# A change to a kernel

A Trainium2 kernel in raw Bass. Each change is traced through the code before it is run; then its result is given, and at the end why.

## The inputs

From the reference program:

~~~python
D_MODEL = 1024
BATCH = 1
SEQ = 512
DEPTH = 1
HEAD_DIM = 64
HEADS_PER_GROUP = D_MODEL // 2 // HEAD_DIM
ATTN_PATTERN = ((128, 1), (512, 4), (2048, 16))
N_ATTN_GROUPS = len(ATTN_PATTERN)
ATTN_WIDTH = HEADS_PER_GROUP * HEAD_DIM
QKV_GROUP_WIDTH = N_ATTN_GROUPS * ATTN_WIDTH
BLK = 128
SSM_WIDTH = D_MODEL // 2
SSM_GROUP = 16
SSM_GROUPS = SSM_WIDTH // SSM_GROUP
SSM_STATE = 64
DT_MIN = 1e-3
DT_MAX = 1e-1
D_FF = ((8 * D_MODEL + 3 * 256 - 1) // (3 * 256)) * 256
EPS = 1e-6
IN_COLS = 3 * QKV_GROUP_WIDTH + SSM_WIDTH + 2 * D_MODEL
SPLIT_POINTS = (QKV_GROUP_WIDTH, 2 * QKV_GROUP_WIDTH, 3 * QKV_GROUP_WIDTH,
                3 * QKV_GROUP_WIDTH + SSM_WIDTH, 3 * QKV_GROUP_WIDTH + SSM_WIDTH + D_MODEL)
kernel_name = "hybrid_gated_dilated_attn_s5_swiglu"
_drawn_inputs = setup_inputs
def setup_inputs(seed: int = 0) -> dict:
    key = jax.random.key(seed)
    ks = jax.random.split(key, 24)
    f32 = jnp.float32
    def normal(k, shape, scale):
        return jax.random.normal(k, shape, f32) * scale
    n_idx = jnp.arange(SSM_STATE, dtype=f32)
    return {
        "x": normal(ks[0], (BATCH, SEQ, D_MODEL), 1.0),
        "g_mix": 1.0 + normal(ks[1], (DEPTH, D_MODEL), 0.02),
        "w_in": normal(ks[2], (DEPTH, D_MODEL, IN_COLS), D_MODEL ** -0.5),
        "g_q": 1.0 + normal(ks[3], (DEPTH, HEAD_DIM), 0.02),
        "g_k": 1.0 + normal(ks[4], (DEPTH, HEAD_DIM), 0.02),
        "w_attn_proj": normal(ks[5], (DEPTH, ATTN_WIDTH, D_MODEL), ATTN_WIDTH ** -0.5),
        "lambda_re": -0.5 + normal(ks[6], (DEPTH, SSM_GROUPS, SSM_STATE), 0.01),
        "lambda_im": math.pi * n_idx + normal(ks[7], (DEPTH, SSM_GROUPS, SSM_STATE), 0.01),
        "log_dt": jax.random.uniform(ks[8], (DEPTH, SSM_GROUPS), f32, math.log(DT_MIN), math.log(DT_MAX)),
        "b_re": normal(ks[9], (DEPTH, SSM_GROUPS, SSM_STATE, SSM_GROUP), (2 * SSM_GROUP) ** -0.5),
        "b_im": normal(ks[10], (DEPTH, SSM_GROUPS, SSM_STATE, SSM_GROUP), (2 * SSM_GROUP) ** -0.5),
        "c_re": normal(ks[11], (DEPTH, SSM_GROUPS, SSM_GROUP, SSM_STATE), (2 * SSM_STATE) ** -0.5),
        "c_im": normal(ks[12], (DEPTH, SSM_GROUPS, SSM_GROUP, SSM_STATE), (2 * SSM_STATE) ** -0.5),
        "d_skip": normal(ks[13], (DEPTH, SSM_WIDTH), 1.0),
        "w_glu_a": normal(ks[14], (DEPTH, SSM_WIDTH, D_MODEL), SSM_WIDTH ** -0.5),
        "w_glu_b": normal(ks[15], (DEPTH, SSM_WIDTH, D_MODEL), SSM_WIDTH ** -0.5),
        "w_out": normal(ks[16], (DEPTH, D_MODEL, D_MODEL), D_MODEL ** -0.5),
        "g_ffn": 1.0 + normal(ks[17], (DEPTH, D_MODEL), 0.02),
        "w_ffn_gate": normal(ks[18], (DEPTH, D_MODEL, D_FF), D_MODEL ** -0.5),
        "w_ffn_up": normal(ks[19], (DEPTH, D_MODEL, D_FF), D_MODEL ** -0.5),
        "w_ffn_down": normal(ks[20], (DEPTH, D_FF, D_MODEL), D_FF ** -0.5),
    }
def setup_inputs(seed=0):
    import zlib
    import numpy as np
    out = dict(_drawn_inputs(seed))
    spreads = {}
    factors = {'g_mix': 8.0,
     'g_q': 8.0,
     'g_k': 8.0,
     'lambda_re': 64.0,
     'lambda_im': 39.088,
     'log_dt': 39.408,
     'b_re': 55.128,
     'b_im': 56.256,
     'c_re': 55.448,
     'c_im': 55.392,
     'g_ffn': 3.942}
    for name, (base, spread) in spreads.items():
        noise = np.random.default_rng([zlib.crc32(name.encode()), seed]).standard_normal(out[name].shape)
        drawn = base * np.exp(spread * noise) if base else spread * noise
        out[name] = __import__('jax').numpy.asarray(drawn.astype(out[name].dtype))
    for name, factor in factors.items():
        out[name] = (out[name] * factor).astype(out[name].dtype)
    return out
~~~

## The kernel

This version passes the check below. Parts that the changes do not touch are left out, as marked.

~~~python
from contextlib import ExitStack
import numpy as np
import concourse.bass as bass
from concourse import mybir
F32 = mybir.dt.float32
F32R = mybir.dt.float32r
ALU = mybir.AluOpType
ACT = mybir.ActivationFunctionType
AX_X = mybir.AxisListType.X
P = 128
SEQ = 512
DM = 1024
TB = SEQ // P
KT = DM // P
HD = 64
NPAIR = 4
AW = 512
FF = 2816
FT = FF // P
FB = FF // 256
EPS = 1e-6
NG = 32
NPR = NG // 2
CH = 16
CL = 8
NC = SEQ // CL
# ... lines 27 to 36 stand in the diff
W_DOWN = W_FFN + 4 * FB
# ... lines 38 to 48 left out
def build(nc, t):
    with ExitStack() as ctx:
        sems = {}
        def sem(name):
            if name not in sems:
                sems[name] = ctx.enter_context(nc.semaphore(name))
            return sems[name]
# ... lines 56 to 63 left out
        ident = sb(ctx, "ident", [P, P])
# ... lines 65 to 73 left out
        minus_half = sb(ctx, "minus_half", [P, 1])
        ones = sb(ctx, "ones", [P, P])
        norm_row = sb(ctx, "norm_row", [P, TB])
        norm_all = sb(ctx, "norm_all", [P, SEQ])
        with nc.sbuf_tensor("early", [P, 34816], F32) as early:
            pass
        at = [0]
        def cut(arena, n, at=at):
            at[0] += n
            return arena[:, at[0] - n:at[0]]
        x_in_f = cut(early, TB * DM)
        zs = cut(early, 2 * TB * AW).rearrange("p (b m c) -> p b m c", b=2, m=TB)
# ... lines 86 to 92 left out
        ca = cut(early, 2 * NPR * (CL + 1) * CH).rearrange("p (r q k c) -> p r q k c", r=2, q=NPR, k=CL + 1)
        toep_f = cut(early, NG * CL * CH)
# ... lines 95 to 99 left out
        apw = cut(early, 2 * (CL + 1) * NPR).rearrange("p (r k q) -> p r k q", r=2, k=CL + 1)
        apn = cut(early, (CL + 1) * NPR).rearrange("p (k q) -> p k q", k=CL + 1)
# ... lines 102 to 108 stand in the diff
        w1T = x_in_f.rearrange("p (r q x) -> p r q x", r=2, q=NPR)
        aB = aB_f.rearrange("p (r q k c) -> p r q k c", r=2, q=NPR, k=CL)
        toep = toep_f.rearrange("p (g x) -> p g x", g=NG)
        rot = rot_f.rearrange("p (r q c) -> p r q c", r=2, q=NPR)
        uc = uc_f.rearrange("p (g c) -> p g c", g=NG)
        m8row = m8row_f.rearrange("p (q c) -> p q c", q=NPR)
# ... lines 115 to 121 stand in the diff
        LR, LI, DT, ZR, ANG, KQ, RR, DEN, SQ, RD, MAG, M8, SIN, S2, COS, NR, T1, T2, CR, CI, ER, EI, FR, FI = range(24)
        sv = [states[:, n, :] for n in range(24)]
        late_stack = ExitStack()
        yT_hi = sb(late_stack, "yT_hi", [P, 4, SEQ], F32R)
# ... lines 126 to 129 left out
        aT_hi = sb(late_stack, "aT_hi", [P, 4, SEQ], F32R)
        aT_lo = sb(late_stack, "aT_lo", [P, 4, SEQ], F32R)
# ... lines 132 to 147 left out
        a_raw = off(0, 2048).rearrange("p (m t) -> p m t", m=4)
        a_tmp = off(2048, 2048).rearrange("p (m t) -> p m t", m=4)
        shares = off(4096, 4096).rearrange("p (s n c) -> p s n c", s=2, n=TB)
        cmb = off(9728, 5 * 2 * 32).rearrange("p (x s n g) -> p x s n g", x=5, s=2, n=TB)
        sgb = off(13856, 2048).rearrange("p (m t) -> p m t", m=4)
        x1 = off(0, 4096).rearrange("p (n c) -> p n c", n=TB)
        xn2 = off(4096, 4096).rearrange("p (n c) -> p n c", n=TB)
        s_raw = off(8192, FT * SEQ).rearrange("p (m t) -> p m t", m=FT)
# ... lines 156 to 158 left out
        ps = ctx.enter_context(nc.psum_tensor("ps", [P, 8, 512], F32))
        z_d = nc.dram_tensor("z_d", (9, SEQ, AW), F32, kind="Internal").ap()
        u_d = nc.dram_tensor("u_d", (NG * CH, CL, NC), F32, kind="Internal").ap()
# ... lines 162 to 166 left out
        gemm_steps = sem("gemm_steps")
        act_evac, dve_evac = sem("act_evac"), sem("dve_evac")
        misc_act, misc_dve = sem("misc_act"), sem("misc_dve")
        params_in = sem("params_in")
        xt_loaded = [sem(f"xt_loaded{n}") for n in range(TB)]
# ... lines 172 to 177 stand in the diff
        sumsq_done, row_r_done, xn_done = sem("sumsq_done"), sem("row_r_done"), sem("xn_done")
        x_turned, hT_hi_done, hT_lo_done = sem("x_turned"), sem("hT_hi_done"), sem("hT_lo_done")
        u_stored, uc_loaded = sem("u_stored"), sem("uc_loaded")
        z_stored, z_sq, z_sum, z_scaled, z_step = sem("z_stored"), sem("z_sq"), sem("z_sum"), sem("z_scaled"), sem("z_step")
        w1_filled, kall_done, kall_out = sem("w1_filled"), sem("kall_done"), sem("kall_out")
# ... lines 183 to 189 left out
        cmb_dve, cmb_act, shares_done, shares_wide, shares_spread, spread_used, a_done, aT_hi_done, aT_lo_done = (
            sem("cmb_dve"), sem("cmb_act"), sem("shares_done"), sem("shares_wide"), sem("shares_spread"), sem("spread_used"), sem("a_done"),
            sem("aT_hi_done"), sem("aT_lo_done"))
        glu_done, mix_mul, mix_done, mix_hi_done, mix_lo_done = (
            sem("glu_done"), sem("mix_mul"), sem("mix_done"), sem("mix_hi_done"), sem("mix_lo_done"))
        x1_in = sem("x1_in")
        s_raw_done, s_hi_done, s_lo_done = sem("mid_done"), sem("mid_hi_done"), sem("mid_lo_done")
# ... lines 197 to 208 left out
        AE_U, DE_U = 0, 4
        AE_Z, DE_Z = AE_U + 18, DE_U + 18
        AE_G, DE_G = AE_Z + 16, DE_Z + 16
# ... lines 212 to 215 left out
        def wait_apart(eng, *waits):
            values = [eng.to_reg(value) for _, value in waits]
            eng.wait_ge(params_in, PARAMS)
            for (s, _), value in zip(waits, values):
                eng.wait_ge(s, value)
        def store_z(eng, sec, par):
            eng.dma_start(z_d[bass.ds(sec, 1)].rearrange("s (m p) c -> p (s m) c", p=P),
                          zs[:, bass.ds(par, 1)].rearrange("p b m c -> p (b m) c")).then_inc(z_stored, 16)
        TAB = {}
        ctx.enter_context(nc.allow_non_contiguous_dma(reason="small parameters"))
        block = ctx.enter_context(nc.Block())
        def in_cols(cc):
            return lambda j, h: t["w_in"][bass.ds((2 * j + h) * P, P), bass.ds(cc * 512, 512)]
# ... lines 229 to 231 left out
        def _(sp):
            def load(w, j, src, slot=None):
                if not (isinstance(w, int) and w < WRAW):
                    sp.wait_ge(w_lo_done, w - WRAW + 1)
                for h in range(2):
                    sp.dma_start(w_raw[:, j % WRAW, h * 512:(h + 1) * 512], src(j, h)).then_inc(raw_landed[j % WRAW], 16)
            sp.dma_start(small[:, 0:SMALL - 1], t["small"]).then_inc(gains_in, 16)
            for j in range(4):
                sp.dma_start(xt[:, 2 * j:2 * j + 2], t["xt"][:, 2 * j:2 * j + 2]).then_inc(xt_loaded[j], 16)
# ... lines 241 to 274 stand in the diff
                src = z_d[sec][:, bass.ds(i * P, P)]
# ... lines 276 to 282 left out
            def load_pair(i, sections):
                for s in sections:
                    load_rows(s, off(s * 512, 512), i, zt_qk_in if s < 4 else zt_k_in)
# ... lines 286 to 295 stand in the diff
                load(W_GATE + 4 * i, 0, in_cols(i + 10))
# ... lines 297 to 340 left out
        def _(pool):
            n_tab = [0]
            def tab(ins):
                n_tab[0] += 1
                ins.then_inc(pool_tab, 1)
                pool.wait_ge(pool_tab, n_tab[0])
# ... lines 347 to 361 left out
            for half in range(2):
# ... lines 363 to 365 left out
                tt(sq[:, at:at + 512], sq[:, at:at + 512], sq[:, at + 512:at + 1024], ALU.add)
            pool.tensor_tensor(sq[:, 0:512], sq[:, 0:512], sq[:, 2048:2560], ALU.add).then_inc(sq_sum, 1)
            tab(pool.memset(bb_f, 0.0))
# ... lines 369 to 378 stand in the diff
            tt(sv[COS], sv[S2], sv[S2], ALU.mult)
            tab(pool.tensor_scalar(sv[COS], sv[COS], -2.0, 1.0, ALU.mult, ALU.add))
# ... lines 381 to 391 left out
            tt(sv[T1], sv[T1], sv[T2], ALU.subtract)
# ... lines 393 to 408 stand in the diff
            cmul(ca[:, 0], ca[:, 1], for_k(apw[:, 0], CL + 1), for_k(apn, CL + 1),
                 for_c(ctr[:, 0], CL + 1), for_c(ctr[:, 1], CL + 1), tmp(CL + 1))
# ... lines 411 to 432 left out
            TAB["all"] = n_tab[0]
            pool.wait_ge(kall_out, 1)
# ... lines 435 to 440 stand in the diff
                n = (j + 1) * CH
                pool.dma_start(toep[j * CH:(j + 1) * CH, :, CL * CH - n:CL * CH], kg[:, :, 0:n]).then_inc(toep_in, 16)
# ... lines 443 to 469 left out
            def hi(w, j):
                act.wait_ge(raw_landed[j % WRAW], (w - j % WRAW) // WRAW * 32 + 32 if isinstance(w, int)
                            else 8 * (w - j % WRAW) + 32)
                if not (isinstance(w, int) and w < WSPL):
                    act.wait_ge(gemm_steps, 4 * w - 4)
                nc.scalar.activation(w_hi[:, j % WSPL], w_raw[:, j % WRAW], ACT.Copy).then_inc(w_hi_done, 1)
            return hi
        def subtracter(dve):
            def lo(w, j):
                dve.wait_ge(w_hi_done, w + 1)
                nc.vector.tensor_tensor(w_lo[:, j % WSPL], w_raw[:, j % WRAW], w_hi[:, j % WSPL].bitcast(F32),
                                        ALU.subtract).then_inc(w_lo_done, 1)
            return lo
        @block.scalar
        def _(act):
            hi = rounder(act)
            def evac(out, m, w_last, func=ACT.Copy):
                act.wait_ge(gemm_steps, 4 * w_last + m + 1)
                nc.scalar.activation(out, ps[:, m], func).then_inc(act_evac, 1)
            def evac_rows(out, m, w_last):
                act.wait_ge(gemm_steps, 4 * w_last + m + 1)
                nc.scalar.activation(out, ps[:, m], ACT.Copy, scale=norm_row[:, m:m + 1]).then_inc(act_evac, 1)
# ... lines 492 to 512 left out
            nc.scalar.activation(sv[M8], sv[ZR], ACT.Exp, scale=float(CL)).then_inc(act_tab, 1)
# ... lines 514 to 517 left out
# ... lines 518 to 541 stand in the diff
                    z_squares(c - 1)
                hi(w0 + 4 * c + 2, 2)
                hi(w0 + 4 * c + 3, 3)
                if not first:
# ... lines 546 to 564 stand in the diff
                nc.scalar.activation(w1T[:, f // 4, f % 4 * 4:f % 4 * 4 + 4].rearrange("p q x -> p (q x)"),
# ... lines 566 to 577 stand in the diff
                                     ).then_inc(misc_act, 1)
            with act.Fori(0, NPAIR // 2) as i2:
                for b in range(2):
# ... lines 581 to 585 left out
                    for u in range(9):
# ... lines 587 to 603 left out
                        if u >= 1:
# ... lines 605 to 609 left out
                            nc.scalar.activation(probT[:, v % 4, k0:512], ps[:, 6, k0:512], ACT.Copy).then_inc(misc_act, 1)
                        if u in (1, 4, 7):
                            hi(W_GATE + u // 3 + 2 + 4 * i, u // 3 + 2)
                    for m in range(4):
# ... lines 614 to 641 stand in the diff
                for m in range(4):
                    act.wait_ge(mix_done, 4 * c + m + 1)
                    nc.scalar.activation(hT_hi[:, 4 * c + m], gate[:, 4 * c + m], ACT.Copy).then_inc(mix_hi_done, 1)
# ... lines 645 to 654 left out
            for j in range(6, 9):
# ... lines 656 to 662 stand in the diff
                    act.wait_ge(s_raw_done, 2 * f + m + 1)
                    evac(sg[:, m], m, W_FFN + 3 + 4 * f, ACT.Silu)
            def mid_hi(row, j, q):
# ... lines 666 to 673 stand in the diff
                    hi(W_DOWN + j + 4 * q, j)
# ... lines 675 to 678 left out
        def _(dve):
            lo = subtracter(dve)
            V = nc.vector
            n_tab = [0]
            def tab(ins):
                n_tab[0] += 1
                ins.then_inc(dve_tab, 1)
                dve.wait_ge(dve_tab, n_tab[0])
# ... lines 687 to 692 left out
            def evac_rows(out, m, w_last):
                dve.wait_ge(gemm_steps, 4 * w_last + m + 1)
                V.tensor_scalar(out, ps[:, m], norm_row[:, m:m + 1], None, ALU.mult).then_inc(dve_evac, 1)
# ... lines 696 to 720 left out
            V.tensor_tensor(dadd, eye16[:, :].unsqueeze(1).to_broadcast([P, 4, CH]),
                            dsk.unsqueeze(2).to_broadcast([P, 4, CH]), ALU.mult).then_inc(dve_tab, 1)
# ... lines 723 to 748 stand in the diff
                dve.wait_ge(z_step, 2 * c + 1)
                V.tensor_scalar(z_ss, z_ss, 1.0 / HD, EPS, ALU.mult, ALU.add).then_inc(z_step, 1)
# ... lines 751 to 757 stand in the diff
                V.tensor_tensor(z_t, z_t, z_ss, ALU.mult).then_inc(z_newton, 1)
                dve.wait_ge(z_newton, 4 * c + 2)
                V.tensor_scalar(z_t, z_t, -0.5, 1.5, ALU.mult, ALU.add).then_inc(z_newton, 1)
                dve.wait_ge(z_newton, 4 * c + 3)
                V.tensor_tensor(z_r, z_r, z_t, ALU.mult).then_inc(z_newton, 1)
                dve.wait_ge(z_newton, 4 * c + 4)
                V.tensor_tensor(zh, zh, z_r.unsqueeze(2).to_broadcast([P, 32, HD]), ALU.mult).then_inc(z_scaled, 1)
            def z_chunk(c, first=False, also=()):
# ... lines 766 to 772 left out
                if not first:
                    z_scale(c - 1)
# ... lines 775 to 784 stand in the diff
# ... lines 785 to 787 left out
# ... lines 788 to 794 stand in the diff
# ... lines 795 to 801 left out
            tmp = kall_f
# ... lines 803 to 805 left out
            def to_states(r, half_step, op):
                for h in range(2):
                    rows = slice(64 * h, 64 * h + 64)
                    ins = V.tensor_tensor(xst[rows, r, :, h, 1:NC], cut_c(turned[r])[rows], cut_c(tmp)[rows], op)
# ... lines 810 to 820 left out
            def turn_im():
# ... lines 822 to 826 left out
            def scan_re():
                scan(V.tensor_tensor_scan(yr, m8row_f, zr, 0.0, ALU.mult, ALU.add))
            def scan_im():
                scan(V.tensor_tensor_scan(yi, m8row_f, zi, 0.0, ALU.mult, ALU.add))
            def back_re():
# ... lines 832 to 835 left out
            def back_im():
# ... lines 837 to 847 stand in the diff
# ... lines 848 to 892 left out
            def combine():
                dve.wait_ge(stats_in, 16)
                step(V.tensor_tensor(cmb[:, 2, 0], stat(0, 0), stat(1, 0), ALU.min))
                for s in range(2):
                    step(V.tensor_tensor(cmb[:, 0, s], cmb[:, 2, 0], stat(s, 0), ALU.subtract), s == 1)
                dve.wait_ge(cmb_act, 1)
                for s in range(2):
                    step(V.tensor_tensor(cmb[:, 3, s], cmb[:, 1, s], stat(s, 1), ALU.mult), s == 1)
                step(V.tensor_tensor(cmb[:, 2, 0], cmb[:, 3, 0], cmb[:, 3, 1], ALU.add))
                step(V.reciprocal(cmb[:, 2, 1], cmb[:, 2, 0]))
                for s in range(2):
                    ins = V.tensor_tensor(cmb[:, 4, s], cmb[:, 1, s], cmb[:, 2, 1], ALU.mult)
                ins.then_inc(shares_done, 1)
            def combined(i):
                dve.wait_ge(shares_spread, 2 * i + 2)
                V.tensor_tensor(a_raw[:, i], o_sum[:, 2 * i], ps[:, 4 + 2 * (i % 2)], ALU.mult)
# ... lines 909 to 937 stand in the diff
                for m in range(4):
                    dve.wait_ge(gemm_steps, 4 * (w + 1) + m + 1)
                    ga = gate[:, 4 * c + m]
                    V.tensor_tensor(ga, ga, ps[:, m], ALU.mult).then_inc(dve_evac, 1)
                    dve.wait_ge(dve_evac, DE_GLU + 4 * c + m + 1)
# ... lines 943 to 953 left out
            for c in range(2):
                for j in range(1, 5):
                    lo(W_OUT + 4 * c + j, j)
                for n in range(TB):
                    dve.wait_ge(gemm_steps, 4 * (W_OUT + 4 * c + 3) + n + 1)
                    xh = x1[:, n, c * 512:(c + 1) * 512]
                    V.tensor_tensor(xh, xh, ps[:, n], ALU.add).then_inc(dve_evac, 1)
# ... lines 961 to 964 left out
# ... lines 965 to 971 stand in the diff
                    dve.wait_ge(act_evac, AE_GLU + m + 1 + 2 * f)
# ... lines 973 to 975 left out
            def mid_lo(row, j):
# ... lines 977 to 984 stand in the diff
                    mid_lo(q * 4 + j, j)
# ... lines 986 to 992 left out
        def _(pe):
            T = nc.tensor
# ... lines 995 to 1013 left out
            def columns(w0, n, how, acts, bank_free, ready=None, bank0=0):
                for j in range(n):
                    jj = j if not isinstance(w0, int) else w0 + j
                    yield from products(w0 + j, jj, j == 0, j == n - 1, how(acts, j), bank_free,
                                        ready and (lambda m, j=j: ready(j, m)), bank0)
# ... lines 1019 to 1028 left out
            def run(gen):
                for _ in gen:
                    pass
            h_acts, y_acts, a_acts = (hT_hi, hT_lo), (yT_hi, yT_lo), (aT_hi, aT_lo)
# ... lines 1033 to 1045 left out
            pe.wait_ge(sq_sum, 1)
# ... lines 1047 to 1054 stand in the diff
            run(columns(W_U, 4, by_feature, h_acts, sums_read, None, 4))
            def alternating(a0, d0):
# ... lines 1057 to 1068 stand in the diff
                    pe.wait_ge(misc_act if f % 2 == 0 else misc_dve, (MA_C if f % 2 == 0 else 0) + (f - 4) // 2 + 1)
# ... lines 1070 to 1074 left out
            for q in range(NPR):
                for r in range(2):
                    ins = T.matmul(ps[32 * (q % 4):32 * (q % 4) + 32, 4, q // 4 * P:(q // 4 + 1) * P],
# ... lines 1078 to 1085 stand in the diff
            for r in range(2):
                for q in range(NPR):
                    for h in range(2):
# ... lines 1089 to 1096 stand in the diff
                out = ps[:, 4 + q // 4, q % 4 * 2 * NC:(q % 4 + 1) * 2 * NC]
# ... lines 1098 to 1127 left out
            def values(i, n, b):
# ... lines 1129 to 1134 left out
                for s, blk, key in terms:
                    g = (0, 0, 1, 2)[blk]
                    for h in range(2):
                        ins = T.matmul(ps[h * HD:(h + 1) * HD, 7, s * P:(s + 1) * P], vt[b][:, g, key, h * HD:(h + 1) * HD],
# ... lines 1139 to 1144 stand in the diff
                    pe.wait_ge(zt_qk_in, 16 * 10 * i + 16 * 10)
                    pe.wait_ge(misc_dve, MD_S + md_scores(7) - MD_PAIR + MD_PAIR * i)
                    def gate_bank_free(m):
                        pe.wait_ge(dve_evac, DE_Z - 3 + m + 4 * i)
# ... lines 1149 to 1175 left out
            def by_act(a0):
                return lambda m: pe.wait_ge(act_evac, a0 + m + 1)
            def by_dve(d0):
                return lambda m: pe.wait_ge(dve_evac, d0 + m + 1)
            pe.wait_ge(yT_lo_done, 4)
# ... lines 1181 to 1190 stand in the diff
                for s in range(2):
# ... lines 1192 to 1195 left out
            pe.wait_ge(shares_wide, 2)
            pe.wait_ge(misc_act, MA_ATT)
# ... lines 1198 to 1206 stand in the diff
                run(columns(W_OUT + 4 * c, 4, by_token, h_acts, by_dve(DE_GLU + 4 + 4 * c), split_rows(mix_lo_done, 0)))
            pe.wait_ge(dve_evac, DE_OUT)
# ... lines 1209 to 1285 left out
~~~

## The check

Each version is built for the chip and then run in the instruction-level simulator with its race detector on. The run must end, and the outputs must be finite and agree with the reference within bounds. A version can fail by a data race, a semaphore race, a deadlock, NaN or inf, wrong values, a read of memory that it has not written, or a refusal by the build. The simulator fills memory that was never written with NaN and refuses most reads of bytes that still belong to an earlier tile.

## Change 1, to the kernel above

~~~diff
--- before.py
+++ after.py
@@ -27,10 +27,11 @@
 WRAW = 4
 WSPL = 2
 W_V0 = 0
-W_U = 4
-W_V = 4
-W_QK = W_V + 12
-W_GATE = W_QK + 24
+W_U = W_V0 + 4
+W_V1 = W_U + 4
+W_QK = W_V1 + 4
+W_V2 = W_QK + 24
+W_GATE = W_V2 + 4
 W_MIX = W_GATE + 16
 W_OUT = W_MIX + 12
 W_FFN = W_OUT + 8
@@ -102,7 +103,7 @@
         z_ss = cut(early, 32)
         z_r = cut(early, 32)
         z_t = cut(early, 32)
-        zsq = cut(early, 2304)
+        zsq = cut(early, 2048)
         xt = x_in_f.rearrange("p (k t) -> p k t", k=KT)
         sq = zs.rearrange("p b m c -> p (b m c)")
         uT = x_in_f[:, 0:4 * SEQ].rearrange("p (m x) -> p m x", m=4)
@@ -115,7 +116,7 @@
         ctr = ctr_f.rearrange("p (r q c) -> p r q c", r=2, q=NPR)
         bb = bb_f.rearrange("p (r q c) -> p r q c", r=2, q=NPR + 1)
         kall = kall_f[:, 0:512].rearrange("p (q x) -> p q x", q=4)
-        bb2 = zsq[:, 0:2 * NPR * 2 * CH].rearrange("p (r q h c) -> p r q h c", r=2, q=NPR, h=2)
+        bb2 = toep_f[:, 2560:2560 + 2 * NPR * 2 * CH].rearrange("p (r q h c) -> p r q h c", r=2, q=NPR, h=2)
         xst = x_in_f.rearrange("p (r q h c) -> p r q h c", r=2, q=NPR, h=2)
         turned = [aB_f[:, n * 1024:(n + 1) * 1024] for n in range(4)]
         ygelu = rot_f
@@ -172,6 +173,7 @@
         gains_in, ident_in = sem("gains_in"), sem("ident_in")
         sq_done, sq_sum, norm_sums, norm_eps, norm_done = (
             sem("sq_done"), sem("sq_sum"), sem("norm_sums"), sem("norm_eps"), sem("norm_done"))
+        norm_spread = sem("norm_spread")
         z_root, z_newton = sem("z_root"), sem("z_newton")
         zt_k_in, yT_in = sem("zt_k_in"), sem("yT_in")
         act_tab, dve_tab, pool_tab = sem("act_tab"), sem("dve_tab"), sem("pool_tab")
@@ -241,34 +243,33 @@
                 load(W_V0 + j, j, in_cols(6))
             pin = lambda dst, src: sp.dma_start(dst, src).then_inc(params_in, 16)
             pin(states[:, LR:DT + 1, :].rearrange("p n q -> p (n q)"), t["poles"])
+            sp.dma_start(ident[:, :], t["ident"]).then_inc(ident_in, 16)
             pin(bc_f, t["bc"])
             pin(masks[:, :], t["masks"])
-            sp.dma_start(ident[:, :], t["ident"]).then_inc(ident_in, 16)
             for j in range(4):
                 load(W_U + j, j, in_cols(9))
-            for c in range(1, 3):
-                for j in range(4):
-                    load(W_V + 4 * c + j, j, in_cols(c + 6))
-                if c == 1:
-                    sp.wait_ge(dve_evac, DE_U + 2)
-                    sp.dma_start(u_d.rearrange("(m p) j c -> p m (j c)", p=P), uT).then_inc(u_stored, 16)
-                    sp.wait_ge(u_stored, 16)
-                    ug = u_d.rearrange("(g h) j c -> h g j c", h=CH)
-                    for j in range(CL):
-                        sp.dma_start(uc[(CL - 1 - j) * CH:(CL - j) * CH], ug[:, :, j, :]).then_inc(uc_loaded, 16)
-                sp.wait_ge(act_evac, AE_U + 2 * c)
-                sp.wait_ge(dve_evac, DE_U + 2 * c)
-                store_z(sp, c + 5, (c + 1) % 2)
-                sp.wait_ge(z_stored, 16 * c)
+            for j in range(4):
+                load(W_V1 + j, j, in_cols(7))
+            sp.wait_ge(dve_evac, DE_U + 2)
+            sp.dma_start(u_d.rearrange("(m p) j c -> p m (j c)", p=P), uT).then_inc(u_stored, 16)
+            sp.wait_ge(u_stored, 16)
+            ug = u_d.rearrange("(g h) j c -> h g j c", h=CH)
+            for j in range(CL):
+                sp.dma_start(uc[(CL - 1 - j) * CH:(CL - j) * CH], ug[:, :, j, :]).then_inc(uc_loaded, 16)
+            sp.wait_ge(act_evac, AE_U + 2)
+            store_z(sp, 6, 0)
+            sp.wait_ge(z_stored, 16)
             for j in range(4):
                 load(W_QK + j, j, in_cols(0))
-            sp.wait_ge(act_evac, AE_U + 6)
-            sp.wait_ge(dve_evac, DE_U + 6)
-            store_z(sp, 8, 0)
-            sp.wait_ge(z_stored, 48)
+            sp.wait_ge(act_evac, AE_U + 4)
+            sp.wait_ge(dve_evac, DE_U + 4)
+            store_z(sp, 7, 1)
+            sp.wait_ge(z_stored, 32)
             with sp.Fori(1, 6) as c:
                 for j in range(4):
                     load(W_QK + 4 * c + j, j, in_cols(c))
+            for j in range(4):
+                load(W_V2 + j, j, in_cols(8))
             for j in range(4):
                 load(W_GATE + j, j, in_cols(10))
             def load_rows(sec, dst, i, done):
@@ -286,10 +287,14 @@
             def load_values(i):
                 for g in range(3):
                     load_rows(6 + g, late[:, bass.ds((i % 2) * V_STEP + (V_AT + g * 512), 512)], i, zt_v_in)
+            sp.wait_ge(z_stored, 16 * 7)
+            load_pair(0, range(4))
             sp.wait_ge(z_stored, 16 * 8)
-            load_pair(0, range(5))
+            load_pair(0, (4, 5))
+            sp.wait_ge(act_evac, AE_Z)
+            sp.wait_ge(dve_evac, DE_Z)
+            store_z(sp, 8, 0)
             sp.wait_ge(z_stored, 16 * 9)
-            load_pair(0, (5,))
             load_values(0)
             sp.wait_ge(y_stored, 16 * CL)
             with sp.Fori(1, NPAIR) as i:
@@ -369,10 +374,6 @@
             pool.wait_ge(norm_eps, 1)
             pool.tensor_tensor(norm_row[:, :], norm_row[:, :], minus_half[:, 0:1].to_broadcast([P, TB]), ALU.pow
                                ).then_inc(norm_done, 1)
-            pool.wait_ge(norm_eps, 2)
-            pool.tensor_tensor(norm_all[:, :], norm_all[:, :], minus_half[:, 0:1].to_broadcast([P, SEQ]), ALU.pow
-                               ).then_inc(norm_done, 1)
-            tab(pool.memset(toep_f, 0.0))
             pool.wait_ge(act_tab, 5)
             pool.wait_ge(dve_tab, 14)
             pool.wait_ge(params_in, PARAMS)
@@ -393,16 +394,16 @@
             tt(sv[CI], sv[T1], sv[RD], ALU.mult)
             over_ch = lambda a: a.unsqueeze(2).to_broadcast([P, NPR, CH])
             cmul(bb[:, 0, 0:NPR, :], bb[:, 1, 0:NPR, :], bnat[:, 0], bnat[:, 1], over_ch(sv[CR]), over_ch(sv[CI]),
-                 zsq[:, 0:NPR * CH].rearrange("p (q c) -> p q c", q=NPR))
+                 toep_f[:, 0:NPR * CH].rearrange("p (q c) -> p q c", q=NPR))
             for k, n in ((1, 1), (2, 2), (4, 4)):
                 at_k = lambda r: apw[:, r, k:k + 1, :].to_broadcast([P, n, NPR])
                 cmul(apw[:, 0, k + 1:k + 1 + n, :], apw[:, 1, k + 1:k + 1 + n, :],
                      apw[:, 0, 1:1 + n, :], apw[:, 1, 1:1 + n, :], at_k(0), at_k(1),
-                     zsq[:, 0:n * NPR].rearrange("p (k q) -> p k q", k=n))
+                     toep_f[:, 0:n * NPR].rearrange("p (k q) -> p k q", k=n))
             tab(pool.tensor_scalar(apn, apw[:, 1], -1.0, None, ALU.mult))
             for_k = lambda a, n: a[:, 0:n, :].rearrange("p k q -> p q k").unsqueeze(3).to_broadcast([P, NPR, n, CH])
             for_c = lambda a, n: a.unsqueeze(2).to_broadcast([P, NPR, n, CH])
-            tmp = lambda n: zsq[:, 0:NPR * n * CH].rearrange("p (q k c) -> p q k c", q=NPR, k=n)
+            tmp = lambda n: toep_f[:, 0:NPR * n * CH].rearrange("p (q k c) -> p q k c", q=NPR, k=n)
             cmul(aB[:, 0], aB[:, 1], for_k(apw[:, 0], CL), for_k(apw[:, 1], CL),
                  for_c(bb[:, 0, 0:NPR], CL), for_c(bb[:, 1, 0:NPR], CL), tmp(CL))
             pool.wait_ge(misc_act, MA_C)
@@ -435,6 +436,7 @@
             for q in range(4):
                 pool.dma_start(k_d.rearrange("(r q h) c x -> q (h c) r x", r=4, q=4)[q],
                                kall[32 * q:32 * q + 32]).then_inc(k_stored, 16)
+            tab(pool.memset(toep_f, 0.0))
             pool.wait_ge(k_stored, 64)
             kg = k_d.rearrange("g c x -> c g x")
             for j in range(CL):
@@ -518,24 +520,23 @@
             hi(W_U, 0)
             nc.scalar.activation(ctr_f[:, 256:512], ctr_f[:, 256:512], ACT.Copy, scale=-1.0).then_inc(misc_act, 1)
             act.wait_ge(norm_done, 1)
-            act.wait_ge(norm_sums, 2)
             for m in (0, 2):
                 evac_rows(zs[:, 0, m], m, W_V0 + 3)
             for j in range(1, 5):
                 hi(W_U + j, j)
             def z_squares(c):
-                act.wait_ge(act_evac, AE_Z - 10 + 2 * c)
-                act.wait_ge(dve_evac, DE_Z - 10 + 2 * c)
+                act.wait_ge(act_evac, AE_Z - 12 + 2 * c)
+                act.wait_ge(dve_evac, DE_Z - 12 + 2 * c)
                 if not isinstance(c, int) or c > 0:
                     wait_apart(act, (z_sum, c))
-                zc = zs[:, bass.ds((c + 1) % 2, 1)].rearrange("p b m c -> p (b m c)")
+                zc = zs[:, bass.ds(c % 2, 1)].rearrange("p b m c -> p (b m c)")
                 nc.scalar.activation(zsq[:, 0:2048], zc, ACT.Square).then_inc(z_sq, 1)
             def z_roots(c):
                 wait_apart(act, (z_sum, c + 1))
                 nc.scalar.activation(z_r, z_r, ACT.Sqrt).then_inc(z_root, 1)
             def z_leaves(c):
-                wait_apart(act, (z_stored, 16 * c + 48), (z_scaled, c + 1))
-                store_z(act, c, (c + 1) % 2)
+                wait_apart(act, (z_stored, 16 * c + 32), (z_scaled, c + 1))
+                store_z(act, c, c % 2)
             def z_chunk(w0, c, first):
                 hi(w0 + 4 * c + 1, 1)
                 if not first:
@@ -546,19 +547,17 @@
                     z_roots(c - 1)
                 hi(w0 + 4 * c + 4, 4)
                 if first:
-                    act.wait_ge(z_stored, 32)
+                    act.wait_ge(z_stored, 16)
                 else:
                     z_leaves(c - 1)
                 for m in (0, 2):
-                    evac_rows(zs[:, bass.ds((c + 1) % 2, 1), m].rearrange("p b c -> p (b c)"), m, w0 + 4 * c + 3)
-            for c in range(1, 3):
-                for j in range(1, 5):
-                    hi(W_V + 4 * c + j, j)
-                if c == 2:
-                    act.wait_ge(z_stored, 16)
-                for m in (0, 2):
-                    evac_rows(zs[:, c % 2, m], m, W_V + 4 * c + 3)
+                    evac_rows(zs[:, bass.ds(c % 2, 1), m].rearrange("p b c -> p (b c)"), m, w0 + 4 * c + 3)
+            for j in range(1, 5):
+                hi(W_V1 + j, j)
+            for m in (0, 2):
+                evac_rows(zs[:, 1, m], m, W_V1 + 3)
             z_chunk(W_QK, 0, True)
+            z_chunk(W_QK, 1, False)
             act.wait_ge(uc_loaded, 16 * CL)
             for f in (0, 2, 4, 6):
                 act.wait_ge(w1_filled, f + 1)
@@ -566,12 +565,8 @@
                                      ps[:, 4 + f % 4], ACT.Copy).then_inc(misc_act, 1)
             act.wait_ge(kall_done, 1)
             nc.scalar.activation(kall_f[:, 0:512], ps[:, 4], ACT.Copy).then_inc(misc_act, 1)
-            act.wait_ge(pool_tab, TAB["ca"])
-            with act.Fori(1, 6) as c:
+            with act.Fori(2, 7) as c:
                 z_chunk(W_QK, c, False)
-            z_squares(5)
-            z_roots(5)
-            z_leaves(5)
             for b in range(4):
                 act.wait_ge(y_done, b + 1)
                 nc.scalar.activation(ygelu[:, b * 512:(b + 1) * 512], ps[:, 4 + b], ACT.Gelu_apprx_tanh
@@ -614,28 +609,34 @@
                         g = gate[:, bass.ds(i * 4 + m, 1)].rearrange("p b c -> p (b c)")
                         act.wait_ge(dve_evac, DE_Z + m + 1 + 4 * i)
                         nc.scalar.activation(g, g, ACT.Sigmoid).then_inc(act_evac, 1)
+            def widened():
+                act.wait_ge(shares_done, 1)
+                for k in range(2):
+                    nc.scalar.activation(shares[:, k].rearrange("p n (g e) -> p (n g) e", e=HD),
+                                         cmb[:, 4, k].rearrange("p n g -> p (n g)").unsqueeze(2).to_broadcast([P, 32, HD]),
+                                         ACT.Copy).then_inc(shares_wide, 1)
             w = W_MIX
-            for c in range(2):
-                hi(w + 1, w + 1)
-                if c:
-                    act.wait_ge(cmb_dve, 3)
-                    nc.scalar.activation(cmb[:, 1], cmb[:, 0], ACT.Exp).then_inc(cmb_act, 1)
-                hi(w + 2, w + 2)
-                if c:
-                    act.wait_ge(shares_done, 1)
-                    for k in range(2):
-                        nc.scalar.activation(shares[:, k].rearrange("p n (g e) -> p (n g) e", e=HD),
-                                             cmb[:, 4, k].rearrange("p n g -> p (n g)").unsqueeze(2).to_broadcast([P, 32, HD]),
-                                             ACT.Copy).then_inc(shares_wide, 1)
-                    act.wait_ge(glu_done, 4)
-                for m in range(4):
-                    evac(sgb[:, m], m, w + 1, ACT.Sigmoid)
-                hi(w + 3, w + 3)
-                hi(w + 4, w + 4)
-                w += 4
+            hi(w + 1, w + 1)
+            hi(w + 2, w + 2)
+            for m in range(4):
+                evac(sgb[:, m], m, w + 1, ACT.Sigmoid)
+            hi(w + 3, w + 3)
+            act.wait_ge(cmb_dve, 3)
+            nc.scalar.activation(cmb[:, 1], cmb[:, 0], ACT.Exp).then_inc(cmb_act, 1)
+            hi(w + 4, w + 4)
+            widened()
+            w += 4
+            hi(w + 1, w + 1)
+            hi(w + 2, w + 2)
+            act.wait_ge(glu_done, 4)
+            for m in range(4):
+                evac(sgb[:, m], m, w + 1, ACT.Sigmoid)
+            hi(w + 3, w + 3)
+            hi(w + 4, w + 4)
+            act.wait_ge(a_done, 4)
             for k in range(4):
-                act.wait_ge(a_done, 4)
                 nc.scalar.activation(aT_hi[:, k], a_raw[:, k], ACT.Copy).then_inc(aT_hi_done, 1)
+            w += 4
             for c in range(2):
                 hi(w + 1, w + 1)
                 hi(w + 2, w + 2)
@@ -656,7 +657,7 @@
                 hi(W_OUT + j, j)
             half_squares(1, row_ss2)
             gained(gffnT)
-            with act.Fori(0, FB) as f:
+            def silus(f):
                 for j in range(1, 5):
                     hi(W_FFN + j + 4 * f, j)
                 for m in range(2):
@@ -666,8 +667,11 @@
                 act.wait_ge(gemm_steps, 4 * (W_DOWN + j - 1) + 4 * q if isinstance(q, int) else 4 * (W_DOWN + j - 1) + 4 * q)
                 nc.scalar.activation(yT_hi[:, j % 2], s_raw[:, bass.ds(row, 1)].rearrange("p b c -> p (b c)"),
                                      ACT.Copy).then_inc(s_hi_done, 1)
+            with act.Fori(0, FB - 1) as f:
+                silus(f)
             act.wait_ge(s_raw_done, 3)
-            mid_hi(0, 0, 0)
+            nc.scalar.activation(yT_hi[:, 0], s_raw[:, 0], ACT.Copy).then_inc(s_hi_done, 1)
+            silus(FB - 1)
             act.wait_ge(s_raw_done, 2 + 2 * FB)
             with act.Fori(0, FT // 4) as q:
                 for j in range(1, 5):
@@ -723,26 +727,24 @@
             dve.wait_ge(norm_sums, 1)
             V.tensor_scalar(norm_row[:, :], ps[:, 6, 0:2 * TB].rearrange("p (n e) -> p n e", e=2)[:, :, 0], 1.0 / DM, EPS,
                             ALU.mult, ALU.add).then_inc(norm_eps, 1)
-            dve.wait_ge(norm_sums, 2)
-            V.tensor_scalar(norm_all[:, :], ps[:, 7], 1.0 / DM, EPS, ALU.mult, ALU.add).then_inc(norm_eps, 1)
             lo(W_U, 0)
-            dve.wait_ge(norm_done, 2)
+            dve.wait_ge(norm_done, 1)
             for m in (1, 3):
                 evac_rows(zs[:, 0, m], m, W_V0 + 3)
+            dve.wait_ge(norm_spread, 1)
+            V.tensor_copy(norm_all[:, :], ps[:, 7]).then_inc(norm_eps, 1)
             for j in range(1, 5):
                 lo(W_U + j, j)
+            dve.wait_ge(norm_eps, 2)
             for m in range(4):
                 dve.wait_ge(gemm_steps, 4 * (W_U + 3) + m + 1)
                 V.tensor_tensor(uT[:, m].rearrange("p (j c) -> p j c", j=CL),
                                 ps[:, 4 + m].rearrange("p (c j) -> p j c", j=CL),
                                 norm_all[:, :].rearrange("p (c j) -> p j c", j=CL), ALU.mult).then_inc(dve_evac, 1)
-            for c in range(1, 3):
-                for j in range(1, 5):
-                    lo(W_V + 4 * c + j, j)
-                if c == 2:
-                    dve.wait_ge(z_stored, 16)
-                for m in (1, 3):
-                    evac_rows(zs[:, c % 2, m], m, W_V + 4 * c + 3)
+            for j in range(1, 5):
+                lo(W_V1 + j, j)
+            for m in (1, 3):
+                evac_rows(zs[:, 1, m], m, W_V1 + 3)
             def z_sums(c):
                 dve.wait_ge(z_sq, c + 1)
                 V.tensor_reduce(z_ss, zsq[:, 0:2048].rearrange("p (g e) -> p g e", e=HD), AX_X, ALU.add).then_inc(z_step, 1)
@@ -751,7 +753,7 @@
                 dve.wait_ge(z_step, 2 * c + 2)
                 V.reciprocal(z_r, z_ss).then_inc(z_sum, 1)
             def z_scale(c):
-                zh = zs[:, bass.ds((c + 1) % 2, 1)].rearrange("p b m (g e) -> p (b m g) e", e=HD)
+                zh = zs[:, bass.ds(c % 2, 1)].rearrange("p b m (g e) -> p (b m g) e", e=HD)
                 wait_apart(dve, (z_root, c + 1))
                 V.tensor_tensor(z_t, z_r, z_r, ALU.mult).then_inc(z_newton, 1)
                 dve.wait_ge(z_newton, 4 * c + 1)
@@ -775,10 +777,11 @@
                 lo(W_QK + 4 * c + 4, 4)
                 for step in also[1:2]:
                     step()
-                dve.wait_ge(z_stored, 16 * c + 32)
+                dve.wait_ge(z_stored, 16 * c + 16)
                 for m in (1, 3):
-                    evac_rows(zs[:, bass.ds((c + 1) % 2, 1), m].rearrange("p b c -> p (b c)"), m, W_QK + 4 * c + 3)
+                    evac_rows(zs[:, bass.ds(c % 2, 1), m].rearrange("p b c -> p (b c)"), m, W_QK + 4 * c + 3)
             z_chunk(0, True)
+            z_chunk(1)
             dve.wait_ge(uc_loaded, 16 * CL)
             for f in (1, 3, 5, 7):
                 dve.wait_ge(w1_filled, f + 1)
@@ -788,7 +791,7 @@
             dve.wait_ge(misc_act, MA_K)
             kd = kall[:, :, 0:CH]
             V.tensor_tensor(kd, kd, dadd, ALU.add).then_inc(kall_out, 1)
-            with dve.Fori(1, 3) as c:
+            with dve.Fori(2, 4) as c:
                 z_chunk(c)
             n_scan = [0]
             def scan(ins, sync=True):
@@ -837,11 +840,9 @@
                 scan(V.tensor_tensor(cut_c(zi), cut_c(yi), cut_c(r_re), ALU.mult), False)
                 scan(V.tensor_tensor(cut_c(tmp), cut_c(yr), cut_c(r_im), ALU.mult))
                 to_states(1, scan, ALU.add)
-            z_chunk(3, also=(turn_re, turn_im))
-            z_chunk(4, also=(scan_re, scan_im))
-            z_chunk(5, also=(back_re, back_im))
-            z_sums(5)
-            z_scale(5)
+            z_chunk(4, also=(turn_re, turn_im))
+            z_chunk(5, also=(scan_re, scan_im))
+            z_chunk(6, also=(back_re, back_im))
             def add_o(i, n):
                 V.tensor_copy(o_sum[:, bass.ds(2 * i, 1), n * P:(n + 1) * P].rearrange("p b t -> p (b t)"), ps[:, 7, 0:P])
                 V.tensor_copy(o_sum[:, bass.ds(2 * i + 1, 1)].rearrange("p o (x y b) -> p (o b) y x", y=4, b=4)[:, n],
@@ -909,29 +910,32 @@
                 V.tensor_tensor(a_tmp[:, i], o_sum[:, 2 * i + 1], ps[:, 5 + 2 * (i % 2)], ALU.mult).then_inc(spread_used, 1)
                 dve.wait_ge(spread_used, i + 1)
                 V.tensor_tensor(a_raw[:, i], a_raw[:, i], a_tmp[:, i], ALU.add).then_inc(a_done, 1)
-            w = W_MIX
-            for c in range(2):
-                lo(w + 1, w + 1)
-                if c:
-                    combine()
-                lo(w + 2, w + 2)
-                lo(w + 3, w + 3)
-                if c:
-                    for i in range(2):
-                        combined(i)
-                lo(w + 4, w + 4)
-                if c:
-                    for i in range(2, NPAIR):
-                        combined(i)
-                    for k in range(4):
-                        dve.wait_ge(aT_hi_done, k + 1)
-                        V.tensor_tensor(aT_lo[:, k], a_raw[:, k], aT_hi[:, k].bitcast(F32), ALU.subtract
-                                        ).then_inc(aT_lo_done, 1)
+            def gated(c, w):
                 for m in range(4):
                     dve.wait_ge(gemm_steps, 4 * (w + 3) + m + 1)
                     dve.wait_ge(act_evac, AE_G + 4 * c + m + 1)
                     V.tensor_tensor(sgb[:, m], sgb[:, m], ps[:, m], ALU.mult).then_inc(dve_evac, 1)
-                w += 4
+            w = W_MIX
+            for j in range(1, 4):
+                lo(w + j, w + j)
+            combine()
+            lo(w + 4, w + 4)
+            gated(0, w)
+            w += 4
+            lo(w + 1, w + 1)
+            lo(w + 2, w + 2)
+            for i in range(2):
+                combined(i)
+            lo(w + 3, w + 3)
+            for i in range(2, NPAIR):
+                combined(i)
+            lo(w + 4, w + 4)
+            for k in range(4):
+                dve.wait_ge(aT_hi_done, k + 1)
+                V.tensor_tensor(aT_lo[:, k], a_raw[:, k], aT_hi[:, k].bitcast(F32), ALU.subtract
+                                ).then_inc(aT_lo_done, 1)
+            gated(1, w)
+            w += 4
             for c in range(2):
                 lo(w + 1, w + 1)
                 lo(w + 2, w + 2)
@@ -965,7 +969,7 @@
             V.engine_nop().then_inc(s_raw_done, 1)
             V.engine_nop().then_inc(s_raw_done, 1)
             turn_lo(gffnT)
-            with dve.Fori(0, FB) as f:
+            def swiglu(f):
                 for j in range(1, 5):
                     lo(W_FFN + j + 4 * f, j)
                 for m in range(2):
@@ -977,8 +981,11 @@
                 dve.wait_ge(s_hi_done, row + 1)
                 V.tensor_tensor(yT_lo[:, j % 2], s_raw[:, bass.ds(row, 1)].rearrange("p b c -> p (b c)"),
                                 yT_hi[:, j % 2].bitcast(F32), ALU.subtract).then_inc(s_lo_done, 1)
+            with dve.Fori(0, FB - 1) as f:
+                swiglu(f)
+            mid_lo(0, 0)
+            swiglu(FB - 1)
             dve.wait_ge(s_raw_done, 2 + 2 * FB)
-            mid_lo(0, 0)
             with dve.Fori(0, FT // 4) as q:
                 for j in range(1, 5):
                     lo(W_DOWN + j + 4 * q, j)
@@ -1047,8 +1054,13 @@
             for n in range(TB):
                 ins = T.matmul(ps[:, 6, 2 * n:2 * n + 2], sq[:, n * P:(n + 1) * P], ones[:, 0:2], start=True, stop=True)
             ins.then_inc(norm_sums, 1)
-            T.matmul(ps[:, 7], ones[:, :], sq[:, 0:SEQ], start=True, stop=True).then_inc(norm_sums, 1)
             run(v0)
+            pe.wait_ge(ident_in, 16)
+            pe.wait_ge(norm_done, 1)
+            for n in range(TB):
+                ins = T.matmul(ps[:, 7, n * P:(n + 1) * P], norm_row[:, n:n + 1].to_broadcast([P, P]), ident[:, :],
+                               start=True, stop=True)
+            ins.then_inc(norm_spread, 1)
             def sums_read(m):
                 if m >= 2:
                     pe.wait_ge(norm_eps, m - 1)
@@ -1057,12 +1069,11 @@
                 def free(m):
                     pe.wait_ge(act_evac if m % 2 == 0 else dve_evac, (a0 if m % 2 == 0 else d0) + m // 2 + 1)
                 return free
-            for c in range(1, 3):
-                run(columns(W_V + 4 * c, 4, by_token, h_acts, alternating(2 * c - 2, 0 if c == 1 else DE_U + 2)))
-            run(columns(W_QK, 4, by_token, h_acts, alternating(AE_U + 4, DE_U + 4)))
+            run(columns(W_V1, 4, by_token, h_acts, alternating(0, 0)))
+            with pe.Fori(0, 2) as c:
+                run(columns(W_QK + 4 * c, 4, by_token, h_acts, alternating(AE_U + 2 + 2 * c, DE_U + 2 + 2 * c)))
             pe.wait_ge(pool_tab, TAB["ca"])
             pe.wait_ge(misc_act, MA_C)
-            pe.wait_ge(ident_in, 16)
             pe.wait_ge(dve_evac, DE_U + 2)
             for f in range(8):
                 if f >= 4:
@@ -1078,8 +1089,8 @@
                                    bb2[:, r, q].rearrange("p h c -> p (h c)"),
                                    ca[:, r, q, 0:CL].rearrange("p k c -> p (k c)"), start=r == 0, stop=r == 1)
             ins.then_inc(kall_done, 1)
-            with pe.Fori(1, 3) as c:
-                run(columns(W_QK + 4 * c, 4, by_token, h_acts, alternating(AE_U + 4 + 2 * c, DE_U + 4 + 2 * c)))
+            with pe.Fori(2, 4) as c:
+                run(columns(W_QK + 4 * c, 4, by_token, h_acts, alternating(AE_U + 2 + 2 * c, DE_U + 2 + 2 * c)))
             pe.wait_ge(uc_loaded, 16 * CL)
             pe.wait_ge(misc_act, MA_K)
             pe.wait_ge(misc_dve, MD_W1)
@@ -1089,8 +1100,8 @@
                         ins = T.matmul(ps[64 * h:64 * h + 64, 4 + 2 * r + q // 8, q % 8 * NC:(q % 8 + 1) * NC],
                                        w1T[:, r, q, 64 * h:64 * h + 64], uc[:, 2 * q + h], start=True, stop=True)
             ins.then_inc(s_done, 1)
-            with pe.Fori(3, 6) as c:
-                run(columns(W_QK + 4 * c, 4, by_token, h_acts, alternating(AE_U + 4 + 2 * c, DE_U + 4 + 2 * c)))
+            with pe.Fori(4, 7) as c:
+                run(columns(W_QK + 4 * c, 4, by_token, h_acts, alternating(AE_U + 2 + 2 * c, DE_U + 2 + 2 * c)))
             pe.wait_ge(xst_done, 1)
             pe.wait_ge(toep_in, 16 * CL)
             for q in range(NPR):
@@ -1139,6 +1150,8 @@
                                        probT[:, (2 * n + h) % 4, blk * P:(blk + 1) * P],
                                        start=blk in ((0 if n else 1), 2), stop=blk in (1, 3))
                 ins.then_inc(o_done, 1)
+            pe.wait_ge(act_evac, AE_Z)
+            pe.wait_ge(dve_evac, DE_Z)
             with pe.Fori(0, NPAIR // 2) as i2:
                 for b in range(2):
                     i = i2 * 2 + b
@@ -1181,10 +1194,9 @@
             w = W_MIX
             run(columns(w, 2, by_feature, y_acts, by_act(AE_G - 4)))
             run(columns(w + 2, 2, by_feature, y_acts, by_act(AE_G)))
-            run(columns(w + 4, 2, by_feature, y_acts, by_dve(DE_G)))
-            glu = columns(w + 6, 2, by_feature, y_acts, by_act(AE_G + 4))
+            second = columns(w + 4, 2, by_feature, y_acts, by_dve(DE_G))
             for _ in range(4):
-                next(glu)
+                next(second)
             def spread(i):
                 if i >= 2:
                     pe.wait_ge(spread_used, i - 1)
@@ -1198,9 +1210,10 @@
             pe.wait_ge(misc_dve, MD_ATT)
             for i in range(2):
                 spread(i)
-            run(glu)
+            run(second)
             for i in range(2, NPAIR):
                 spread(i)
+            run(columns(w + 6, 2, by_feature, y_acts, by_act(AE_G + 4)))
             for c in range(2):
                 run(columns(w + 8 + 2 * c, 2, by_feature, a_acts, by_dve(DE_G + 4 + 4 * c), split_rows(aT_lo_done, 0)))
             for c in range(2):
~~~

### Trace

1. The hunks, in order.
- Constants: order V0, U, V1, QK, V2, gate. W_V0=0, W_U=4, W_V1=8, W_QK=12, W_V2=36, W_GATE=40.
- `zsq` 2304 to 2048; `bb2` moves to `toep_f[:, 2560:...]`.
- New semaphore `norm_spread`.
- SP: earlier `ident` load, two early value sections, store of section 8 late, `load_pair(0)` split.
- Pool: no `norm_all` pow; scratch in `toep_f`; its memset goes after `kall_out`.
- Act and DVE: `zs` parity `c % 2`, chunks 0 to 6, evacuation and store constants, `norm_all` copied from bank 7.
- Act, DVE and PE in the mix phase: combine and spread move.
- Act and DVE in the FFN: row 0 is split before the last `f`.
- PE: four spread matmuls, new loop bounds, waits on AE_Z and DE_Z.

2. Weight numbering. `W_QK + 4 * c` at c=6 is 36 = W_V2, so seven chunks cover QK and V2. W_GATE was 4+12+24=40 and still is 40. The SP loads run 8..11, 12..15, 16..35, 36..39, 40..43, in order. This closes.

3. Evacuation counts. Act: V0 gives 2, V1 gives 4, QK chunk c gives 6+2c, V2 gives 18 = AE_Z. DVE: V0 gives 2, U gives 6, V1 gives 8, chunk c gives 10+2c, V2 gives 22 = DE_Z. `z_squares(0)` waits AE_Z-12=6 and DE_Z-12=10, both chunk 0; `z_squares(5)` waits 16 and 20, both chunk 5. On PE, V1 waits up to 2 and 2 (V0 read). QK c=0 waits act 3,4 and dve 7,8, which is V1; c=6 waits act 15,16, which is chunk 5. All agree.

4. `zs` reuse. Stores reach 16 (V0), 32 (V1), 48+16c (chunk c). Chunk 0 overwrites half 0 after `z_stored` 16. Chunk 1 overwrites half 1: DVE waits 16*1+16=32, Act waits 32 in `z_leaves(0)`. Chunk 2 needs 48: DVE waits 48, Act waits 48. Chunk 6 needs section 4 stored, 112: both wait 112. Only one store is outstanding at a time, so one semaphore cannot be met early by a partial later DMA. `store_z(sp, 8, 0)` follows AE_Z, DE_Z and the 128 wait.

5. Norm path. PE waits `norm_done` 1 and `ident_in` 16, then multiplies `norm_row[:, n:n+1].to_broadcast([P, P])` by `ident`: out[m,t] = norm_row[t, n], the row form wanted, finite and with a single nonzero term. Both operands are SBUF F32, 128 columns, one bank. Each `start=True` clears bits of bank 7 but not data, as the Trainium skill's PSUM page states. No accumulation is open there. A zero free step leaves dim 0 stepping one row, so the partition rule holds.

6. Could W_U overwrite bank 7 before the copy? `sums_read(3)` waits `norm_eps` 2, which the copy now increments. The copy waits `norm_spread` 1, and `norm_all` is read after DVE's own `norm_eps` 2 wait. Cycle check: DVE needs V0 matmuls and Pool's pow; Pool needs only `norm_eps` 1. No cycle. Dropping `norm_sums` 2 is sound: the removed matmul was the last later reader of `sq`, and `norm_done` 1 follows `norm_sums` 1 through DVE and Pool.

7. Pool scratch. `toep_f` is 32*8*16=4096. The largest temporary is 16*9*16=2304, below 2560; `bb2` spans 2560..3584. It is read by the kernel matmuls. The memset now follows `kall_out`, which follows `misc_act` MA_K, which follows `kall_done`. So the readers have finished. The Toeplitz DMAs come after `tab(...)` has waited. `TAB["ca"]` is recounted by Python. `zsq` is now only for squares, so Act's removed TAB wait has no remaining buffer to guard in the printed lines. The initialising lines of `bb2` are left out.

8. Early chunk 1. PE runs chunks 0 and 1, transposes, kernels, chunks 2 and 3, states, chunks 4 to 6. DVE runs 0, 1, w1, kernels, 2, 3, then turn in 4, scan in 5, back in 6. `s_done` precedes chunk 4 on PE; `xst_done` comes from chunk 6 on DVE, after PE's need for bank frees of chunk 5 only. No wait points backwards.

9. Early reloads over the old arena. `load_pair(0, range(4))` waits 112, so sections 0..4 are stored; `(4, 5)` waits 128, so section 5 is stored. Data is right. Do the destinations hit live bytes? SP first passes `load(W_GATE + 3)`, which waits `w_lo_done` 40, in DVE's last chunk; the scans are then finished, as they were before. The newly live half is `zs[:, 1]`, early columns 6144..8192. `yT_hi`, `aT_hi`, `aT_lo` and the left-out `yT_lo` would fill 8192 columns before the late arena if it has the same shape, so it would start past `zs`. Section 5's columns `off(2560, 512)` are now written possibly beside `back_im`; the exact overlay is in left-out lines. Nothing printed shows a collision, but this is the least covered access.

10. Mix phase. DVE: lo 57,58,59, combine, lo 60, gated. Act: hi 57,58, sigmoid, hi 59, exp, hi 60, widen. `hi(60)` needs product 58, whose bank wait is the sigmoid just issued; lo 60 follows combine. Combine needs `cmb_act`, issued after hi 59, which lo 59 needs: consistent. The exp waits `cmb_dve` 3, incremented before combine's wait on `cmb_act`.

11. Second half. PE product 60 needs gated(0); then spread 0,1; product 61; sigmoid 61; hi 63; lo 63. `hi(62)` needs product 60, before the spreads, so lo 62 and combined(0) proceed. Spread 2 waits `spread_used` 1, available. Product 62 comes after spread 3 and waits the sigmoid; `hi(64)` needs product 62 and is before `a_done`, and combined(3) precedes lo 64. Product 63 needs lo 63. No cycle. Spread uses banks 4..7, products 0..3. Where `stats_in` is issued is left out; if SP issued it after a load needing lo 60, combine would block, and no printed line shows that.

12. FFN. Row 0 of `s_raw` is final at `s_raw_done` 3 (two nops and one product). Act then writes `yT_hi[:, 0]`; the mix matmuls that read it ended before later `gemm_steps` waits. DVE `mid_lo(0, 0)` waits `s_hi_done` 1. Both precede the last `f` on each queue, and Act's wait of 3 is met by f=0. With integer w=120 the landed count is 120//4*32+32=992, the same as 8*120+32. The loops 0..9 plus 10 cover FB=11.

13. PE's new AE_Z and DE_Z waits come after chunk 6 evacuations, which depend on no later PE work. Closed.

14. Weighing: every printed count, parity and dependency agrees. The riskiest new access is section 5's reload beside the last scan step, closed for data by `sp.wait_ge(z_stored, 16 * 8)` but with its address overlap unseen; next is the earlier combine. The forecast is that the version passes.

Verdict before the run: it passes the check (chance of passing: 79 in 100).

### Result

The version passed the check. It also gave the right result on a Trainium2 chip.

## Why change 1 passed

A near version failed with a data race:

~~~text
RaceCondition: Single-core race (core 0)
WRITE(early) without proper synchronization with prior op READ(early) which is Pool instruction #36, but this WRITE is only synchronized with Pool instructions through #14.
Prior Instruction I-767 :  PL TensorTensor wait:S[pool_tab]>=28 out=[dt.float32@early_set+10000:[[34816, 128], [1, 256]]] in=[dt.float32@early_set+10000:[[34816, 128], [1, 256]], dt.float32@early_set+30192:[[34816, 128], [1, 256]]] op=AluOpType.add  update:S[pool_tab]++1
[cut]
~~~

From that version to this one (the hunks that bear on the fault; one other is left out):

~~~diff
--- before.py
+++ after.py
@@ -104,5 +104,5 @@
         z_r = cut(early, 32)
         z_t = cut(early, 32)
-        zsq = cut(early, 2304)
+        zsq = cut(early, 2048)
         xt = x_in_f.rearrange("p (k t) -> p k t", k=KT)
         sq = zs.rearrange("p b m c -> p (b m c)")
@@ -117,5 +117,5 @@
         bb = bb_f.rearrange("p (r q c) -> p r q c", r=2, q=NPR + 1)
         kall = kall_f[:, 0:512].rearrange("p (q x) -> p q x", q=4)
-        bb2 = zsq[:, 0:2 * NPR * 2 * CH].rearrange("p (r q h c) -> p r q h c", r=2, q=NPR, h=2)
+        bb2 = toep_f[:, 2560:2560 + 2 * NPR * 2 * CH].rearrange("p (r q h c) -> p r q h c", r=2, q=NPR, h=2)
         xst = x_in_f.rearrange("p (r q h c) -> p r q h c", r=2, q=NPR, h=2)
         turned = [aB_f[:, n * 1024:(n + 1) * 1024] for n in range(4)]
@@ -375,5 +375,4 @@
             pool.tensor_tensor(norm_row[:, :], norm_row[:, :], minus_half[:, 0:1].to_broadcast([P, TB]), ALU.pow
                                ).then_inc(norm_done, 1)
-            tab(pool.memset(toep_f, 0.0))
             pool.wait_ge(act_tab, 5)
             pool.wait_ge(dve_tab, 14)
@@ -396,14 +395,14 @@
             over_ch = lambda a: a.unsqueeze(2).to_broadcast([P, NPR, CH])
             cmul(bb[:, 0, 0:NPR, :], bb[:, 1, 0:NPR, :], bnat[:, 0], bnat[:, 1], over_ch(sv[CR]), over_ch(sv[CI]),
-                 zsq[:, 0:NPR * CH].rearrange("p (q c) -> p q c", q=NPR))
+                 toep_f[:, 0:NPR * CH].rearrange("p (q c) -> p q c", q=NPR))
             for k, n in ((1, 1), (2, 2), (4, 4)):
                 at_k = lambda r: apw[:, r, k:k + 1, :].to_broadcast([P, n, NPR])
                 cmul(apw[:, 0, k + 1:k + 1 + n, :], apw[:, 1, k + 1:k + 1 + n, :],
                      apw[:, 0, 1:1 + n, :], apw[:, 1, 1:1 + n, :], at_k(0), at_k(1),
-                     zsq[:, 0:n * NPR].rearrange("p (k q) -> p k q", k=n))
+                     toep_f[:, 0:n * NPR].rearrange("p (k q) -> p k q", k=n))
             tab(pool.tensor_scalar(apn, apw[:, 1], -1.0, None, ALU.mult))
             for_k = lambda a, n: a[:, 0:n, :].rearrange("p k q -> p q k").unsqueeze(3).to_broadcast([P, NPR, n, CH])
             for_c = lambda a, n: a.unsqueeze(2).to_broadcast([P, NPR, n, CH])
-            tmp = lambda n: zsq[:, 0:NPR * n * CH].rearrange("p (q k c) -> p q k c", q=NPR, k=n)
+            tmp = lambda n: toep_f[:, 0:NPR * n * CH].rearrange("p (q k c) -> p q k c", q=NPR, k=n)
             cmul(aB[:, 0], aB[:, 1], for_k(apw[:, 0], CL), for_k(apw[:, 1], CL),
                  for_c(bb[:, 0, 0:NPR], CL), for_c(bb[:, 1, 0:NPR], CL), tmp(CL))
@@ -438,4 +437,5 @@
                 pool.dma_start(k_d.rearrange("(r q h) c x -> q (h c) r x", r=4, q=4)[q],
                                kall[32 * q:32 * q + 32]).then_inc(k_stored, 16)
+            tab(pool.memset(toep_f, 0.0))
             pool.wait_ge(k_stored, 64)
             kg = k_d.rearrange("g c x -> c g x")
@@ -566,5 +566,4 @@
             act.wait_ge(kall_done, 1)
             nc.scalar.activation(kall_f[:, 0:512], ps[:, 4], ACT.Copy).then_inc(misc_act, 1)
-            act.wait_ge(pool_tab, TAB["ca"])
             with act.Fori(2, 7) as c:
                 z_chunk(W_QK, c, False)
~~~

The easiest place to break is chunk 1, moved out of the loop. `z_chunk(W_QK, 1, False)` calls `z_squares(0)`, and Act writes `zsq[:, 0:2048]` before the SSM preparation must be finished. Its evacuation waits (6 and 10) reach Pool only through the early norm work.

The near version still used `zsq` as Pool's `cmul` scratch and as `bb2`. Its `act.wait_ge(pool_tab, TAB["ca"])` stood after chunk 1, just before `act.Fori(2, 7)`, too late. The message names the prior read: a Pool TensorTensor over 256 columns, out at 10000, second input at 30192. That matches the first `cmul`, whose scratch was `zsq[:, 0:NPR * CH]`. The writer is not named; it is likely the Square of `z_squares(0)`, known to follow Pool only through #14 while the read is #36.

This version puts the scratch in `toep_f[:, 0:2304]` at most and `bb2` in columns 2560 to 3584, so no printed Pool access to `zsq` remains and the late wait can go. `toep_f` is now dirty, so its memset comes after `kall_out`, which follows `misc_act`, Act's copy and `kall_done`; the Toeplitz DMAs come after that memset. The deciding rule, from the message, is that a write needs an ordering with every earlier read of the same bytes.

The trace in hindsight. The forecast was right. Step 7 decided it: `zsq` is only for squares, the scratch (2304) ends below 2560, and the memset follows the last reader of `bb2`. It did not say why that matters, namely that Act's Square in chunk 1 now runs before Pool need be finished, and step 14 ranked other accesses as riskiest. Steps 7, 9 and 11 leaned on left-out lines: the filling of `bb2`, the placement of the late arena, and where `stats_in` is issued. The pass settles in the simulator that section 5's reload does not race, that `bb2` is written before it is read, and that the earlier `combine()` does not block. The chip run also gave the right result.

To carry over. When a step is peeled out of a loop and runs earlier, check each buffer it writes against scratch uses by other engines, and whether the wait that guarded them still stands before the first write; if scratch moves into a buffer that must be zeroed, the zeroing must follow the last scratch reader.
